# A change to a kernel

A Trainium2 kernel in Tile. Each change is traced through the code before it is run; then its result is given, and at the end why.

## The inputs

From the reference program:

~~~python
D_MODEL = 1024
BATCH = 1
SEQ = 512
DEPTH = 2
CHUNK = 64
Q_BLOCK = 128
PLE_DIM = 256
D_FF = 2816
CONV_DIM = 512
CONV_GROUPS = 8
CONV_K = 3
N_HEADS = 8
NOPE_DIM = 128
ROPE_DIM = 64
V_DIM = 128
Q_LORA = 384
KV_LORA = 256
ROPE_THETA = 10000.0
EPS = 1e-6
QK_DIM = NOPE_DIM + ROPE_DIM
ATTN_SCALE = QK_DIM ** -0.5
IN_SPLITS = (CONV_DIM, CONV_DIM, CONV_DIM, Q_LORA, KV_LORA, ROPE_DIM, D_MODEL, D_MODEL)
IN_COLS = sum(IN_SPLITS)
kernel_name = "hybrid_conv_mla_macaron_ple_trunk"
_drawn_inputs = setup_inputs
def setup_inputs(seed: int = 0) -> dict:
    key = jax.random.key(seed)
    ks = jax.random.split(key, 24)
    f32 = jnp.float32
    def w(k, shape, fan_in):
        return jax.random.normal(k, shape, f32) * (fan_in ** -0.5)
    def gain(k, shape):
        return 1.0 + 0.05 * jax.random.normal(k, shape, f32)
    x = jax.random.normal(ks[0], (BATCH, SEQ, D_MODEL), f32)
    p = jax.random.normal(ks[1], (DEPTH, BATCH, SEQ, PLE_DIM), f32)
    offset = jax.random.randint(ks[2], (BATCH, 1), 0, 4096, dtype=jnp.int32)
    positions = offset + jnp.arange(SEQ, dtype=jnp.int32)[None, :]
    return {
        "x": x,
        "p": p,
        "positions": positions,
        "ffn1_norm": gain(ks[3], (DEPTH, D_MODEL)),
        "ffn1_w_gu": w(ks[4], (DEPTH, D_MODEL, 2 * D_FF), D_MODEL),
        "ffn1_w_down": w(ks[5], (DEPTH, D_FF, D_MODEL), D_FF),
        "mix_norm": gain(ks[6], (DEPTH, D_MODEL)),
        "w_in": w(ks[7], (DEPTH, D_MODEL, IN_COLS), D_MODEL),
        "conv_w": w(ks[8], (DEPTH, CONV_K, CONV_DIM), CONV_K),
        "w_conv_out": w(ks[9], (DEPTH, CONV_DIM, D_MODEL), CONV_DIM),
        "q_norm": gain(ks[10], (DEPTH, Q_LORA)),
        "kv_norm": gain(ks[11], (DEPTH, KV_LORA)),
        "w_uq": w(ks[12], (DEPTH, Q_LORA, N_HEADS * QK_DIM), Q_LORA),
        "w_ukv": w(ks[13], (DEPTH, KV_LORA, N_HEADS * (NOPE_DIM + V_DIM)), KV_LORA),
        "w_mla_out": w(ks[14], (DEPTH, N_HEADS * V_DIM, D_MODEL), N_HEADS * V_DIM),
        "w_o": w(ks[15], (DEPTH, D_MODEL, D_MODEL), D_MODEL),
        "ffn2_norm": gain(ks[16], (DEPTH, D_MODEL)),
        "ffn2_w_gu": w(ks[17], (DEPTH, D_MODEL, 2 * D_FF), D_MODEL),
        "ffn2_w_down": w(ks[18], (DEPTH, D_FF, D_MODEL), D_FF),
        "ple_norm": gain(ks[19], (DEPTH, D_MODEL)),
        "w_ple_gate": w(ks[20], (DEPTH, D_MODEL, D_MODEL), D_MODEL),
        "w_ple_proj": w(ks[21], (DEPTH, PLE_DIM, D_MODEL), PLE_DIM),
        "final_norm": gain(ks[22], (D_MODEL,)),
    }
def setup_inputs(seed=0):
    import zlib
    import numpy as np
    out = dict(_drawn_inputs(seed))
    spreads = {}
    factors = {'q_norm': 8.0, 'kv_norm': 8.0, 'ple_norm': 5.139}
    for name, (base, spread) in spreads.items():
        noise = np.random.default_rng([zlib.crc32(name.encode()), seed]).standard_normal(out[name].shape)
        drawn = base * np.exp(spread * noise) if base else spread * noise
        out[name] = __import__('jax').numpy.asarray(drawn.astype(out[name].dtype))
    for name, factor in factors.items():
        out[name] = (out[name] * factor).astype(out[name].dtype)
    return out
~~~

## The kernel

This version passes the check below. Parts that the changes do not touch are left out, as marked.

~~~python
import math
from contextlib import ExitStack, nullcontext
import concourse.bass as bass
import concourse.tile as tile
from concourse import mybir
from concourse._compat import with_exitstack
from concourse.masks import make_identity
F32 = mybir.dt.float32
F32R = mybir.dt.float32r
I32 = mybir.dt.int32
AF = mybir.ActivationFunctionType
ALU = mybir.AluOpType
AX = mybir.AxisListType
P = 128
CHUNK = 64
N_HEADS = 8
NOPE = 128
ROPE = 64
VD = 128
EPS = 1e-6
ROPE_THETA = 10000.0
SCALE = float((NOPE + ROPE) ** -0.5)
TWO_PI_PARTS = (6.28125, 0.001922607421875, 1.2695789337158203e-05, 3.958120942115784e-09, 1.0231815394945443e-11)
N_BIG = 44
N_PAIR = 8
N_RAW = 10
N_WH = 4
class Stream:
    def __init__(self, nc, src, sp, wp):
        self.nc, self.src, self.sp, self.wp = nc, src, sp, wp
        self.halves = []
        self.tiles = None
        self.ahead = []
    def buffer(self, name):
        return self.sp.tile([P, 1024], F32, tag="st", name=name)
    def raw(self, tiles, step=1024, between=(), first=None):
        i = len(self.halves)
        self.halves.append(tiles)
        st = self.buffer(f"st{i}")
        for j, c in enumerate(range(0, 1024, step)):
            (first if first and c == 0 else self.nc.sync).dma_start(out=st[:, c:c + step], in_=self.src[i][:, c:c + step])
            for x in between[j] if between else ():
                self.nc.sync.dma_start(**x)
        return st
    def load_ahead(self, between, first=None):
        tiles = []
        self.ahead.append((tiles, self.raw(tiles, 512, between, first), 512))
    def split(self, src, step=1024):
        i = self.n_split = getattr(self, "n_split", -1) + 1
        hi = self.wp.tile([P, 1024], F32R, tag="wh", name=f"wh{i}")
        lo = self.wp.tile([P, 1024], F32R, tag="wl", name=f"wl{i}")
        for c in range(0, 1024, step):
            w = slice(c, c + step)
            if i == c == 0:
                self.nc.vector.tensor_copy(hi[:, w], src[:, w])
            else:
                self.nc.scalar.copy(hi[:, w], src[:, w])
            self.nc.vector.tensor_tensor(lo[:, w], src[:, w], hi[:, w].bitcast(F32), ALU.subtract)
        return hi, lo
    def close(self):
        self.tiles = None
    def fill(self):
        return 0 if self.tiles is None else len(self.tiles) % 8
    def fits(self, n):
        return self.fill() + n <= 8
    def pairs_fit(self, n, after):
        return all((self.fill() + after + 2 * i) % 8 < 7 for i in range(n))
    def get(self, *tiles):
        c = self.fill()
        assert self.fits(len(tiles))
# ... lines 71 to 79 left out
        return self.hi[:, w], self.lo[:, w]
    def halves_of(self, *tiles):
        h, l = self.get(*tiles)
        h3, l3 = (a.rearrange("p (k c) -> p k c", c=P) for a in (h, l))
        self.nc.scalar.copy(l3[:, :, :P // 2], h3[:, :, :P // 2].bitcast(F32))
        self.nc.gpsimd.memset(h3[:, :, P // 2:].bitcast(F32), 0.0)
        return l, h
    def kept(self, tiles, buffer):
        res = []
        st = self.raw(tiles)
        for c in range(0, 1024, 512):
            hi, lo = buffer(f"kh{c}", F32R), buffer(f"kl{c}", F32R)
            self.nc.scalar.copy(hi, st[:, c:c + 512])
            self.nc.vector.tensor_tensor(lo, st[:, c:c + 512], hi.bitcast(F32), ALU.subtract)
            res.append((hi, lo))
        return res
    def wide(self, name, l, k, f):
        return [(name, l, k * P, f * 512 + i * P) for i in range(4)]
    def col(self, name, l, c, rows, r0=0):
        return [(name, l, r0 + k * P, c) for k in range(rows // P)]
class Quad:
    def __init__(self, W, quarters):
        self.W = W
        for q in ("a11", "a21", "a22", "a12"):
            setattr(self, q, W.raw(quarters[q]))
    def part(self, j):
        W = self.W
        tt = W.nc.vector.tensor_tensor
        if j == 1:
            return W.split(self.a11)
        if j == 2:
            return W.split(self.a12)
        if j == 4:
            return W.split(self.a22)
        if j == 3:
            tt(self.a12, self.a12, self.s, ALU.subtract)
            return W.split(self.a12)
        if j == 6:
            tt(self.a11, self.a11, self.a21, ALU.subtract)
            self.s = W.buffer("s")
            tt(self.s, self.a22, self.a11, ALU.subtract)
            return W.split(self.s)
        if j == 5:
            tt(self.a21, self.a21, self.a22, ALU.add)
            return W.split(self.a21)
        return W.split(self.a11)
class HiLo(tuple):
    pair = None
def pack(halves, n_halves, arrays):
    import numpy as np
    out = np.zeros((n_halves, P, 8, P), np.float32)
    for i, tiles in enumerate(halves):
        for j, (name, l, r, c) in enumerate(tiles):
            a = arrays[name][l]
            cs = (c,) if isinstance(c, int) else c
            w = P // len(cs)
            for n, c0 in enumerate(cs):
                out[i, :, j, n * w:(n + 1) * w] = a[r:r + P, c0:c0 + w]
    return out.reshape(n_halves, P, 8 * P)
@with_exitstack
def trunk_kernel(ctx, tc, dims, x, p, positions, gains, rope_c, final_row, weights, out):
    nc = tc.nc
    S, D, DEPTH, PD, DFF, CONV, QL, KL = dims
    KD = D // P
    NT = S // P
    assert S == 512
    cp = ctx.enter_context(tc.tile_pool(name="cp", bufs=1))
    gp = ctx.enter_context(tc.tile_pool(name="gp", bufs=N_BIG))
    sp = ctx.enter_context(tc.tile_pool(name="sp", bufs=N_RAW))
    wp = ctx.enter_context(tc.tile_pool(name="wp", bufs=N_WH))
    ep = ctx.enter_context(tc.tile_pool(name="ep", bufs=4))
    rp = ctx.enter_context(tc.tile_pool(name="rp", bufs=2))
    xp = ctx.enter_context(tc.tile_pool(name="xp", bufs=N_PAIR))
    W = Stream(nc, weights, sp, wp)
    def G(name, dt=F32):
        return gp.tile([P, S], dt, tag="g", name=name)
    class Banks:
        def __init__(self):
            self.scope, self.n = None, 0
        def close(self):
            if self.scope is not None:
                self.scope.close()
            self.scope = ExitStack()
            self.n += 1
        def pool(self, name, bufs):
            return self.scope.enter_context(tc.tile_pool(name=f"{name}{self.n}", bufs=bufs, space=bass.MemoryType.PSUM,
                                                         reuse_waits="tile"))
        def eight(self):
            self.close()
            self.single = self.pool("mp", 8)
        def paired(self):
            self.close()
            self.chain, self.seeded, self.single = self.pool("bp", 2), self.pool("ap", 1), self.pool("mp", 2)
    banks = Banks()
    ctx.callback(lambda: banks.scope.close())
    def PS(name):
        return banks.single.tile([P, 512], F32, tag="mm", name=name)
    def two(pool, name):
        return pool.tile([P, 1024], F32, tag="bb", name=name).rearrange("p (w t) -> p w t", t=512)
    def PB(name):
        return two(banks.chain, name)
    def PA(name):
        return two(banks.seeded, name)
    def halves(t):
        return [t[:, 0, :], t[:, 1, :]]
    def X(name):
        t = xp.tile([P, 1024], F32R, tag="x", name=name).rearrange("p (a t) -> p a t", t=S)
        v = HiLo((t[:, 0, :], t[:, 1, :]))
        v.pair = t
        return v
    def split(src, name, scale=None, paired=False):
        v = X(name) if paired else (G(name + "h", F32R), G(name + "l", F32R))
        split_to(*v, src, scale)
        return v
    def split_to(hi, lo, src, scale=None):
        if scale is None:
            nc.scalar.copy(hi, src)
            return nc.vector.tensor_tensor(lo, src, hi.bitcast(F32), ALU.subtract)
        else:
            nc.scalar.activation(hi, src, AF.Copy, scale=scale)
            return nc.vector.scalar_tensor_tensor(lo, src, scale, hi.bitcast(F32), ALU.mult, ALU.subtract)
    def mm3(ps, w, v, first, last, seeded=False):
        (wh, wl), (vh, vl) = w, v
        nc.tensor.matmul(ps, wh, vh, start=first, stop=False, skip_group_check=seeded)
        nc.tensor.matmul(ps, wh, vl, start=False, stop=False, skip_group_check=seeded)
        return nc.tensor.matmul(ps, wl, vh, start=False, stop=last, skip_group_check=seeded)
    def proj(tiles, vs, name, ps=None):
        ps = PS(name) if ps is None else ps
        o = ps[:, :vs[0][0].shape[1]]
        for k, (t, v) in enumerate(zip(tiles, vs)):
            proj.last = mm3(o, W.get(t), v, k == 0, k == len(tiles) - 1)
        return ps
    def projs(cols_, vs, pss, part_by_part=False):
        for k, (vh, vl) in enumerate(vs):
            ws = [W.get(tiles[k]) for tiles in cols_]
            if k == 0 and part_by_part:
                for ps, (wh, _) in zip(pss, ws):
                    nc.tensor.matmul(ps, wh, vh, start=True, stop=False)
                for ps, (_, wl) in zip(pss, ws):
                    nc.tensor.matmul(ps, wl, vh, start=False, stop=False)
                for ps, (wh, _) in zip(pss, ws):
                    nc.tensor.matmul(ps, wh, vl, start=False, stop=False)
                continue
            for ps, w in zip(pss, ws):
                mm3(ps, w, (vh, vl), k == 0, k == len(vs) - 1)
        return pss
    ones = cp.tile([P, P], F32R, tag="ones", name="ones")
    nc.vector.memset(ones.bitcast(F32), 1.0)
    cols = cp.tile([P, gains.shape[1]], F32, tag="cols", name="cols")
    nc.sync.dma_start(out=cols, in_=gains)
    ident = cp.tile([P, P], F32, tag="ident", name="ident")
    make_identity(nc, ident)
    eps_t = cp.tile([P, 1], F32, tag="eps", name="eps_t")
    nc.vector.memset(eps_t, EPS)
    hpi = cp.tile([P, 1], F32, tag="hpi", name="hpi")
# ... lines 235 to 237 left out
    for nm, layers, width in (("ffn1", DEPTH, D), ("mix", DEPTH, D), ("ffn2", DEPTH, D), ("ple", DEPTH, D),
                              ("q", DEPTH, QL), ("kv", DEPTH, KL), ("conv", 3 * DEPTH, CONV)):
# ... lines 240 to 242 left out
    assert r0 == gains.shape[1]
    def gain(nm, l, k):
        c = col_at[nm, l] + k
        return cols[:, c:c + 1]
    h = [cp.tile([P, S], F32, tag=f"h{k}", name=f"h{k}") for k in range(KD)]
    class Squares:
        def __init__(self, name):
            self.name, self.acc = name, None
        def add(self, t):
            w = t.shape[1]
            if self.acc is None:
                self.acc = G(self.name + "acc")[:, :w]
                nc.scalar.activation(self.acc, t, AF.Square)
                return
            sq = G(self.name + "sq")[:, :w]
            nc.scalar.activation(sq, t, AF.Square)
            nc.vector.tensor_tensor(self.acc, self.acc, sq, ALU.add)
        def parts(self):
            return split(self.acc, self.name + "a")
    def rms(acc, n, name, scale=1.0, ps=None):
        ah, al = acc
        ps = PS(name + "ps") if ps is None else ps
        nc.tensor.matmul(ps, ones, ah, start=True, stop=False)
        nc.tensor.matmul(ps, ones, al, start=False, stop=True)
        r, t, ms = (rp.tile([P, S], F32, tag=g, name=name + w) for g, w in (("r", "r"), ("w", "t"), ("w", "ms")))
        nc.scalar.activation(r, ps, AF.Abs_reciprocal_sqrt, scale=1.0 / n, bias=eps_t)
        nc.scalar.activation(t, r, AF.Square)
        nc.scalar.activation(ms, ps, AF.Identity, scale=1.0 / n, bias=eps_t)
        nc.vector.scalar_tensor_tensor(t, t, -0.5 * scale, ms, ALU.mult, ALU.mult)
        nc.vector.scalar_tensor_tensor(r, t, 1.5 * scale, r, ALU.add, ALU.mult)
        return r
    def normed(nm, l, name, after=None, paired=True):
        xs, sq = [], Squares(name)
        for k in range(KD):
            xs.append(split(h[k], f"{name}x{k}", gain(nm, l, k), paired))
            sq.add(h[k])
            if after:
                after(k, xs)
        return xs, sq.parts()
    banks.paired()
    x_loads = [dict(out=h[k], in_=x[k * P:(k + 1) * P, :]) for k in range(KD)]
    for k in range(0, KD, 2):
        W.load_ahead(((x_loads[k],), (x_loads[k + 1],)), nc.scalar if k == 0 else None)
    warm = cp.tile([P, 1], F32, tag="warm", name="warm")
    nc.scalar.activation(warm, eps_t, AF.Copy)
    idle, one = PA("idle"), ones.bitcast(F32)
    for i in range(8):
        nc.tensor.matmul(idle[:, 0, :P], one, one, start=True, stop=True)
    nc.tensor.matmul(idle[:, 1, :].rearrange("p (a t) -> p a t", t=P), one, one.unsqueeze(1).to_broadcast([P, 4, P]),
                     start=True, stop=True)
    pt_w = [max(2, NT - j) * P for j in range(NT)]
    pt_z = [pt_w[j] - (NT - j) * P for j in range(NT)]
    def turned_tiles(name):
        out = []
        bufs = [W.buffer(f"{name}pt{i}").bitcast(F32R) for i in range(3)]
        for p_ in "hl":
            t = [b[:, (p_ == "l") * S:][:, :S] for b in bufs]
            t = [t[0], t[1][:, :pt_w[1]], t[2][:, :pt_w[2]], t[2][:, pt_w[2]:]]
            for j in range(NT):
                if pt_z[j]:
                    nc.vector.memset(t[j][:, :pt_z[j]].bitcast(F32), 0.0)
            out.append(t)
        return out
    cosT = cp.tile([P, S], F32, tag="cosT", name="cosT")
    sinT = cp.tile([P, S], F32, tag="sinT", name="sinT")
    def rotary():
        rc = cp.tile([P, 2], F32, tag="rc", name="rc")
        nc.scalar.dma_start(out=rc, in_=rope_c)
        pos_i = gp.tile([P, S], I32, tag="g", name="pos_i")
        nc.scalar.dma_start(out=pos_i, in_=positions.to_broadcast([P, S]))
        ang = G("ang")
        nc.vector.tensor_copy(ang, pos_i)
        yield
        nc.vector.tensor_scalar(ang, ang, rc[:, 0:1], None, ALU.mult)
        yield
        turns, big, sml = G("turns"), G("turn_b"), G("turn_s")
        magic = float(1.5 * 2 ** 23)
        nc.vector.tensor_scalar(turns, ang, 1.0 / (2 * math.pi), None, ALU.mult)
        yield
        nc.vector.tensor_scalar(big, turns, 2.0 ** -15, magic, ALU.mult, ALU.add)
        yield
        nc.vector.tensor_scalar(big, big, magic, None, ALU.subtract)
        yield
        nc.vector.scalar_tensor_tensor(turns, big, -(2.0 ** 15), turns, ALU.mult, ALU.add)
        yield
        nc.vector.tensor_scalar(sml, turns, magic, None, ALU.add)
        yield
        nc.vector.tensor_scalar(sml, sml, magic, None, ALU.subtract)
        yield
        c2 = TWO_PI_PARTS
        yield
        for n_, c_ in ((big, c2[0] * 2 ** 15), (big, c2[1] * 2 ** 15), (sml, c2[0]), (big, c2[2] * 2 ** 15), (sml, c2[1]),
                       (big, c2[3] * 2 ** 15), (sml, c2[2]), (big, c2[4] * 2 ** 15), (sml, c2[3])):
            nc.vector.scalar_tensor_tensor(ang, n_, -c_, ang, ALU.mult, ALU.add)
            yield
        nc.vector.tensor_scalar(big, ang, 1.0 / (2 * math.pi), magic, ALU.mult, ALU.add)
        yield
        nc.vector.tensor_scalar(big, big, magic, None, ALU.subtract)
        yield
        for c_ in c2[:3]:
            nc.vector.scalar_tensor_tensor(ang, big, -c_, ang, ALU.mult, ALU.add)
            yield
        lim = 3.1415925
        nc.vector.tensor_scalar(ang, ang, lim, -lim, ALU.min, ALU.max)
        yield
        nc.vector.scalar_tensor_tensor(big, ang, -1.0, ang, ALU.mult, ALU.min)
        yield
        nc.scalar.activation(cosT, big, AF.Sin, bias=hpi)
        nc.scalar.activation(sinT, ang, AF.Sin, scale=rc[:, 1:2])
    class Halved:
        def __init__(self, nm, l, name):
            self.nm, self.l, self.name = nm, l, name
            self.ys = {p_: [] for p_ in range(1, 8)}
            self.half = {}
        @staticmethod
        def both(v, at):
            return v[0][:, at], v.pair[:, :, at]
        def row(self, j, xs):
            self.own(j, xs)
            self.other(j, xs)
        def own(self, j, xs):
            H = S // 2
            left, right = slice(0, H), slice(H, S)
            x, t = G(f"{self.name}x{j}"), G(f"{self.name}t{j}")
            nc.scalar.mul(x, h[j], gain(self.nm, self.l, j))
            nc.vector.tensor_tensor(t[:, left], x[:, right], x[:, left], ALU.subtract)
            th, tl = G(f"{self.name}t{j}h", F32R), G(f"{self.name}t{j}l", F32R)
            self.ys[1].append(self.both(xs[j], left))
            self.ys[5].append((th[:, left], tl[:, left]))
            self.half[j] = x, t, th, tl
        def other(self, j, xs):
            H = S // 2
            left, right = slice(0, H), slice(H, S)
            k = j + KD // 2
            x, t, th, tl = self.half.pop(j)
            y, u = G(f"{self.name}y{j}"), G(f"{self.name}u{j}")
            nc.scalar.mul(y, h[k], gain(self.nm, self.l, k))
            nc.vector.tensor_tensor(t[:, right], y[:, right], x[:, right], ALU.subtract)
            nc.vector.tensor_tensor(u[:, left], t[:, right], x[:, left], ALU.add)
            nc.vector.tensor_tensor(u[:, right], y[:, left], u[:, left], ALU.subtract)
            split_to(th, tl, t)
            self.ys[7].append((th[:, right], tl[:, right]))
            for p_, at in ((2, left), (3, right)):
                self.ys[p_].append(self.both(xs[k], at))
            for p_, at in ((6, left), (4, right)):
                v = G(f"{self.name}u{j}_{p_}", F32R).rearrange("p (a t) -> p a t", t=H)
                split_to(v[:, 0, :], v[:, 1, :], u[:, at])
                self.ys[p_].append((v[:, 0, :], v))
    class Sevens:
        H = S // 2
        def __init__(self, w, l, name, ys, columns, done):
            self.w, self.l, self.name, self.ys, self.columns, self.done = w, l, name, ys, columns, done
            self.todo = {}
            self.narrow_first = ()
        def quad(self, n):
            if n not in self.todo:
                cs = self.columns(n)
                quarters = {f"a{a_ + 1}{b_ + 1}": [(self.w, self.l, (4 * b_ + k) * P, c) for k in range(4) for c in cs[a_]]
                            for a_ in range(2) for b_ in range(2)}
                self.todo[n] = {"w": Quad(W, quarters)}
            return self.todo[n]
        def tile(self, n, what):
            return G(f"{self.name}{n}{what}").rearrange("p (w t) -> p w t", t=self.H)
        def joint(self, ps, d, j):
            hi, lo = d["w"].part(j)
            at = [slice(i * P, (i + 1) * P) for i in range(8)]
            def wide(last):
                for k, (_, pair) in enumerate(self.ys[j]):
                    for w in range(2):
                        nc.tensor.matmul(ps[:, w, :].rearrange("p (a t) -> p a t", t=self.H), hi[:, at[2 * k + w]], pair,
                                         start=j == 1 and k == 0, stop=last and k == 3, skip_group_check=True)
            def narrow(last):
                for k, (vh, _) in enumerate(self.ys[j]):
                    for w in range(2):
                        nc.tensor.matmul(ps[:, w, :self.H], lo[:, at[2 * k + w]], vh, start=False, stop=last and k == 3,
                                         skip_group_check=True)
            parts = (narrow, wide) if j in self.narrow_first else (wide, narrow)
            for i, part in enumerate(parts):
                part(i == 1)
        def product(self, ps, d, j):
            hi, lo = d["w"].part(j)
            for k, (vh, vl) in enumerate(self.ys[j]):
                for w in range(2):
                    at = slice((2 * k + w) * P, (2 * k + w + 1) * P)
                    for i, (a_, b_) in enumerate(((hi, vh), (hi, vl), (lo, vh))):
                        nc.tensor.matmul(ps[:, w, :], a_[:, at], b_, start=False, stop=k == 3 and i == 2, skip_group_check=True)
        def seed(self, n, what):
            d = self.todo[n]
            d[what] = PA(f"{self.name}{n}{what}")
            nc.scalar.copy(d[what].rearrange("p w t -> p (w t)"), d["b"].rearrange("p w t -> p (w t)"))
        def out(self, n, ps, f, c):
            t = self.tile(n, f"o{f}{c}")
            nc.scalar.copy(t, ps[:, :, self.H:])
            nc.vector.tensor_tensor(t, ps[:, :, :self.H], t, ALU.add)
            self.done(n, f, c, t, t)
        def step(self, n, j):
            d, H = self.quad(n), self.H
            if j == 1:
                d["b"] = PB(f"{self.name}{n}b")
                self.joint(d["b"], d, j)
                self.seed(n, "a")
            elif j == 2:
                self.joint(d["a"], d, j)
                self.out(n, d.pop("a"), 0, 0)
            elif j == 6:
                self.joint(d["b"], d, j)
                self.seed(n, "d")
            elif j == 5:
                self.product(d["d"][:, :, H:], d, j)
                d["c5"] = self.tile(n, "c5")
                nc.scalar.copy(d["c5"], d["d"][:, :, H:])
            elif j == 7:
                self.product(d["b"][:, :, :H], d, j)
                t = d.pop("c5")
                nc.vector.tensor_tensor(t, d["b"][:, :, :H], t, ALU.add)
                self.done(n, 1, 1, t, t)
            elif j == 3:
                self.joint(d["d"], d, j)
                self.out(n, d.pop("d"), 0, 1)
            else:
                self.joint(d["b"], d, j)
                self.out(n, d.pop("b"), 1, 0)
    def ffn(l, nm, name, first=False, beside=iter(()), early=2):
        H = S // 2
        nf = DFF // P
        W.close()
        acts = {}
        ys = Halved(nm, l, name)
        n_whole = 4 if first else 2
        n0 = n_whole // 2
        def finish(n, f, c, src, t):
            i = 2 * n + f
            at = slice(c * H, (c + 1) * H)
            nc.vector.tensor_tensor(t, src, r[:, at].unsqueeze(1).to_broadcast([P, 2, H]), ALU.mult)
            nc.scalar.activation(t[:, 0, :], t[:, 0, :], AF.Silu)
            whole = i in acts
            if not whole:
                acts[i] = G(f"{name}an{i}")
            nc.vector.tensor_tensor(acts[i][:, at], t[:, 1, :], t[:, 0, :], ALU.mult)
            if whole:
                acts[i] = split(acts[i], f"{name}a{i}")
        sevens = Sevens(nm + "_w_gu", l, name, ys.ys, lambda n: [[c + (2 * n + a_) * P for c in (0, DFF)] for a_ in range(2)],
                        finish)
        step = sevens.step
        if not first:
            sevens.narrow_first = (3, 4, 6)
        def early_rows(k, xs):
            if 0 <= k - KD // 2 < early:
                ys.row(k - KD // 2, xs)
        xs, acc = normed(nm, l, name, early_rows)
        pss, pds = {}, {}
        def activate(f):
            g, u = G(f"{name}gn{f}"), G(f"{name}un{f}")
            pg, pu = pss.pop(f)
            nc.vector.tensor_tensor(g, pg, r, ALU.mult)
            nc.scalar.activation(g, g, AF.Silu)
            nc.vector.tensor_tensor(u, pu, r, ALU.mult)
            done = nc.vector.tensor_tensor(u, u, g, ALU.mult)
            acts[f] = split(u, f"{name}a{f}")
            return done.ins
        def down(m, f0, f1, ps=None, last=True, first_=True):
            ps = PS(f"{name}pd{f0}_{m}") if ps is None else ps
            if first_:
                nc.scalar.mul(ps, h[m], 2.0)
            for f in range(f0, f1):
                mm3(ps, W.get((nm + "_w_down", l, f * P, m * P)), acts[f], False, last and f == f1 - 1, True)
            if last:
                nc.scalar.mul(h[m], ps, 0.5)
            return ps
        np_ = nf // 2
        f_last = (np_ - 3) // 2 * 4
        downs = []
        def fill():
            if downs:
                m, f0 = downs.pop(0)
                down(m, f0, f0 + 4)
        def next_quad(n):
            for i, j in enumerate((1, 4, None, 2, 6, None, 5, 7, 3, None, None)):
                next(beside, None)
                if j is None:
                    if i < 9 or downs and downs[0][1] < f_last:
                        fill()
                    continue
                step(n if j == 4 else n + 1, j)
                if j == 6 and n % 2:
                    downs.extend((m, 2 * n - 2) for m in range(KD))
        cs = [[W.col(nm + "_w_gu", l, c + f * P, D) for c in (0, DFF)] for f in range(n_whole)]
        def whole(f):
            return halves(PB(f"{name}p{f}"))
        def norm():
            return rms(acc, D, name, ps=halves(PA(name + "ps"))[0])
        f = n_whole - 1
        if first:
            pss[0], pss[1] = whole(0), whole(1)
            projs(cs[0] + cs[1], xs, pss[0] + pss[1], True)
            r = norm()
            ys.row(0, xs)
            ys.row(1, xs)
            activate(0)
            pss[2] = [PS(f"{name}p{w}2") for w in "gu"]
            projs(cs[2], xs, pss[2])
            second = activate(1)
            ys.own(2, xs)
            ys.own(3, xs)
            step(n0, 1)
            pss[3] = whole(3)
            proj(cs[3][0], xs, None, pss[3][0])
            ys.other(2, xs)
            ys.other(3, xs)
            activate(2)
            with tc.issue_after(proj.last.ins), tc.issue_after(second):
                step(n0, 2)
            proj(cs[3][1], xs, None, pss[3][1])
            with tc.issue_after(proj.last.ins), tc.issue_after(second):
                step(n0, 6)
            activate(3)
            downs.extend((m, 0) for m in range(KD))
            fill()
            with tc.issue_after(second):
                step(n0, 5)
                step(n0, 7)
                step(n0, 3)
            sevens.narrow_first = (3, 4, 6)
            for _ in range(2):
                fill()
        else:
            pss[0] = whole(0)
            projs(cs[0], xs, pss[0])
            r = norm()
            for j in range(early, KD // 2):
                ys.row(j, xs)
            activate(0)
            step(n0, 1)
            pss[1] = [proj(cs[1][0], xs, f"{name}pg1")]
            step(n0, 2)
            step(n0, 6)
            pss[1].append(proj(cs[1][1], xs, f"{name}pu1"))
            step(n0, 5)
            activate(1)
            step(n0, 7)
            step(n0, 3)
        fill()
        for n in range(n0, np_ - 1):
            next_quad(n)
        f0 = f_last
        left = [m for m in range(KD) if (m, f0) in downs]
        assert len(left) == len(downs)
        spare = PA(f"{name}pd")[:, 0, :]
        for m in left[:3]:
            pds[m] = down(m, f0, f0 + 4, spare if len(pds) == 2 else None, last=False)
            if len(pds) == 1:
                step(np_ - 1, 4)
        for _ in beside:
            pass
        for m in left[3:4] + [m for m in range(KD) if m not in left[3:4]]:
            if m in left[3:]:
                down(m, f0, nf, PB(f"{name}pb")[:, 0, :] if m == left[3] else None)
            else:
                down(m, f0 + 4, nf, pds.get(m), first_=m not in pds)
    def rope(src, cos, sin, name):
        t1, t2 = G(name + "t1"), G(name + "t2")
        for a in range(0, P, 64):
            for o, i in ((a, a + 32), (a + 32, a)):
                nc.scalar.copy(t2[o:o + 32, :], src[i:i + 32, :])
        nc.vector.tensor_tensor(t1, src, cos, ALU.mult)
        nc.vector.tensor_tensor(t2, t2, sin, ALU.mult)
        nc.vector.tensor_tensor(t1, t1, t2, ALU.add)
        return t1
    def mixer(l):
        name = f"m{l}"
        W.close()
        xs, acc = normed("mix", l, name)
# ... lines 615 to 630 left out
        ys = Halved("mix", l, name)
# ... lines 632 to 637 left out
        gates = [None] * (2 * KD)
        def take(n, f, c, src, t):
            at = slice(c * (S // 2), (c + 1) * (S // 2))
            if n == 0:
                for w in range(2):
                    nc.vector.tensor_tensor(lats[2 * f + w][:, at], src[:, w, :], r[:, at], ALU.mult)
                return
            nc.vector.tensor_tensor(t, src, r[:, at].unsqueeze(1).to_broadcast([P, 2, S // 2]), ALU.mult)
            for w in range(2):
                i = 4 * (n - 1) + 2 * f + w
                if gates[i] is None:
                    gates[i] = G(f"{name}g{i}")
                nc.scalar.activation(gates[i][:, at], t[:, w, :], AF.Sigmoid)
        def columns(n):
            c0 = o_gc + 4 * (n - 1) * P
            cs = [o_kv, o_kv + P, o_q, o_q + P] if n == 0 else [c0 + i * P for i in range(4)]
            return [cs[:2], cs[2:]]
        step = Sevens("w_in", l, name + "g", ys.ys, columns, take).step
        def latents(ts, nm):
            sq = Squares(name + nm)
            for t in ts:
                sq.add(t)
            return sq
        def lat_norm(ts, sq, nm, scale=1.0):
            rl = rms(sq.parts(), len(ts) * P, name + nm, scale)
            for k, t in enumerate(ts):
                nc.vector.scalar_tensor_tensor(t, t, gain(nm, l, k), rl, ALU.mult, ALU.mult)
        yc = []
        def conv_out(m):
            ps = proj(W.col("w_conv_out", l, m * P, CONV), yc, f"{name}cop{m}")
            nc.vector.tensor_tensor(gates[m], ps, gates[m], ALU.mult)
# ... lines 669 to 706 left out
        class Pair:
            def __init__(self, pr):
                self.n = f"{name}h{pr}"
                self.heads = (2 * pr, 2 * pr + 1)
                self.turned, self.q2, self.kn, self.qn, self.v, self.vw = None, {}, {}, {}, [], None
            def q_rope(self):
                ps = proj(W.col("w_uq", l, tuple(hd * (NOPE + ROPE) + NOPE for hd in self.heads), QL), qc, self.n + "qr")
                self.turned = rope(ps, cosT, sinT, self.n + "qr")
            def q_parts(self):
                for t in range(2):
                    q2 = self.q2[t] = G(f"{self.n}qr{t}", F32R)
                    own, oth = slice(t * 64, t * 64 + 64), slice(64 - t * 64, 128 - t * 64)
                    nc.scalar.copy(q2[own, :], self.turned[own, :])
                    nc.vector.tensor_tensor(q2[oth, :], self.turned[own, :], q2[own, :].bitcast(F32), ALU.subtract)
            def key(self, t, ps=None):
                ps = proj(W.col("w_ukv", l, self.heads[t] * 256, KL), kvc, f"{self.n}kn{t}", ps)
                self.kn[t] = split(ps, f"{self.n}kn{t}")
            def query(self, t, ps=None):
                ps = proj(W.col("w_uq", l, self.heads[t] * (NOPE + ROPE), QL), qc, f"{self.n}qn{t}", ps)
                self.qn[t] = split(ps, f"{self.n}qn{t}")
            def value_weights(self, nxt):
                if nxt and self.vw is None and W.fill() % 4 == 0:
                    hds = self.heads + nxt.heads
                    self.vw = [W.get(*(("w_ukv", l, k * P, hd * 256 + NOPE) for hd in hds)) for k in range(KL // P)]
            def values(self, tb, nxt):
                ps = PS(f"{self.n}v{tb}")
                tok = slice(tb * P, (tb + 1) * P)
                for k, (vh, vl) in enumerate(self.vw):
                    ch, cl = kvc[k][0][:, tok], kvc[k][1][:, tok]
                    nc.tensor.matmul(ps, ch, vh, start=k == 0, stop=False)
                    nc.tensor.matmul(ps, ch, vl, start=False, stop=False)
                    nc.tensor.matmul(ps, cl, vh, start=False, stop=k == len(self.vw) - 1)
                v = split(ps, f"{self.n}v{tb}")
                self.v.append((v, 0))
                nxt.v.append((v, 2 * VD))
            def keys_queries(self, nxt=None, turned=None, pss=((None, None), (None, None))):
                for t in range(2):
                    self.value_weights(nxt)
                    self.key(t, pss[0][t])
                    if t:
                        self.q_parts()
                    self.value_weights(nxt)
                    self.query(t, pss[1][t])
                    if t == 0 and turned:
                        turned()
                self.value_weights(nxt)
                assert self.vw or not nxt
# ... lines 754 to 756 left out
        def conv_outs(n):
            for m in outs[:n]:
                conv_out(m)
            del outs[:n]
# ... lines 761 to 784 left out
        def scores(pr, t, qk):
# ... lines 786 to 788 left out
            sm = ep.tile([P, 16], F32, tag="sm", name=n + "sm")
# ... lines 790 to 808 left out
        def turn(pr, t, e):
            n = f"{name}t{pr}{t}"
            for j in range(NT):
                ps = PS(f"{n}t{j}")
                for i in range(j, NT):
                    nc.tensor.transpose(ps[:, i * P:(i + 1) * P], e[i][:, j * P:(j + 1) * P], ident)
                z = pt_z[j]
                split_to(pt_h[j][:, z:], pt_l[j][:, z:], ps[:, j * P:])
        def mix_v(pr, t, qk):
            n = f"{name}o{pr}{t}"
            ps = PS(n + "av")
            for j in range(NT):
                (vh, vl), c = qk.v[j]
                c += t * VD
                o = ps[:, S - pt_h[j].shape[1]:]
                nc.tensor.matmul(o, vh[:, c:c + VD], pt_h[j], start=j == 0, stop=False)
                nc.tensor.matmul(o, vh[:, c:c + VD], pt_l[j], start=False, stop=False)
                nc.tensor.matmul(o, vl[:, c:c + VD], pt_h[j], start=False, stop=j == NT - 1)
            return split(ps, n + "o", paired=True)
        mla_cols = [W.col("w_mla_out", l, m * P, N_HEADS * VD) for m in range(KD)]
        mla_ps = []
        def mla_part(m, k0, k1):
            if k0 == 0:
                mla_ps.append(PS(f"{name}mop{m}"))
            for k in range(k0, k1):
                mm3(mla_ps[m], W.get(mla_cols[m][k]), heads[k], k == 0, k == N_HEADS - 1)
        pt_h, pt_l = turned_tiles(name)
        heads = []
        NP = N_HEADS // 2
# ... lines 838 to 847 left out
        for pr in range(NP):
            qk = pairs[pr]
            if pr + 1 < NP:
# ... lines 851 to 860 left out
                for tb in range(NT if after else 0):
                    nxt.values(tb, after)
                es = es_n
            else:
                for t in range(2):
                    turn(pr, t, es[t])
                    mla_part(t, 0, N_HEADS - 2)
                    heads.append(mix_v(pr, t, qk))
        mla_part(2, 0, N_HEADS - 2)
        merged = []
        for m in range(KD):
            mla_part(m, N_HEADS - 2 if m < 3 else 0, N_HEADS)
            t = m_b[m]
            nc.vector.tensor_tensor(t, mla_ps[m], t, ALU.mult)
            nc.vector.tensor_tensor(t, t, m_a[m], ALU.add)
            merged.append(split(t, f"{name}mg{m}"))
        banks.paired()
        for m in range(KD):
            ps = proj(W.col("w_o", l, m * P, D), merged, f"{name}wop{m}")
            nc.vector.tensor_tensor(h[m], ps, h[m], ALU.add)
    def ple_parts(l, name):
        pt = []
        for k in range(PD // P):
            t = G(f"{name}pi{k}")
            nc.sync.dma_start(out=t, in_=p[l, k * P:(k + 1) * P, :])
            pt.append(split(t, f"{name}p{k}"))
        return pt
    def ple(l):
        name = f"e{l}"
        pt = ple_parts(l, name)
        xs, acc = normed("ple", l, name, paired=False)
        pss = []
        def add(m):
            pg, pp = pss[m]
            g = rp.tile([P, S], F32, tag="w", name=f"{name}g{m}")
            nc.vector.tensor_tensor(g, pg, r, ALU.mult)
            nc.scalar.activation(g, g, AF.Sigmoid)
            nc.vector.tensor_tensor(g, pp, g, ALU.mult)
            nc.vector.tensor_tensor(h[m], h[m], g, ALU.add)
# ... lines 900 to 909 left out
    def rms_cols(ss, n, name, bias=None):
        fr = cp.tile([P, 16], F32, tag=name, name=name)
        ms, r, t = (fr[:, 4 * j:4 * j + n] for j in range(3))
        first = nc.scalar.activation(r, ss, AF.Abs_reciprocal_sqrt, scale=1.0 / D, bias=eps_t if bias is None else bias)
        nc.vector.tensor_scalar(ms, ss, 1.0 / D, EPS if bias is None else bias, ALU.mult, ALU.add)
        nc.vector.tensor_tensor(t, r, r, ALU.mult)
        nc.vector.scalar_tensor_tensor(t, t, -0.5, ms, ALU.mult, ALU.mult)
        nc.vector.scalar_tensor_tensor(r, t, 1.5, r, ALU.add, ALU.mult)
        return r, first.ins
    def ple_last(l):
        name = f"e{l}"
        pt = ple_parts(l, name)
        NF = D // 512
        rows = [G(f"fg{f}") for f in range(NF)]
        for f in range(NF):
            nc.sync.dma_start(out=rows[f], in_=final_row[:, f * 512:(f + 1) * 512].to_broadcast([P, 512]))
        def toks(t):
            return slice(t * P, (t + 1) * P)
        def mm3w(o, v, t, w, first, last):
            (vh, vl), (wh, wl) = v, w
            nc.tensor.matmul(o, vh[:, toks(t)], wh, start=first, stop=False)
            nc.tensor.matmul(o, vh[:, toks(t)], wl, start=False, stop=False)
            nc.tensor.matmul(o, vl[:, toks(t)], wh, start=False, stop=last)
        def all_tokens(w_name, f, vs, nm, after=None, pss=None):
            pss = pss or [PS(f"{name}{nm}{f}_{t}") for t in range(NT)]
            for k, v in enumerate(vs):
                w = W.get(*W.wide(w_name, l, k, f))
                for t in range(NT):
                    mm3w(pss[t], v, t, w, k == 0, k == len(vs) - 1)
                if after:
                    after(k)
            return pss
        def inputs(f, pss=None):
            res = []
            for t, ps in enumerate(all_tokens("w_ple_proj", f, pt, "pp", pss=pss)):
                o = G(f"{name}in{f}_{t}")
                nc.scalar.copy(o, ps)
                res.append(o)
            return res
        hT = {}
        def turn(t, f, keep=False):
            ps = PS(f"{name}t{t}_{f}")
            for c in range(4):
                nc.tensor.transpose(ps[:, c * P:(c + 1) * P], h[4 * f + c][:, toks(t)], ident)
            hT[t, f] = ps
            if keep:
                hT[t, f] = G(f"{name}h{t}_{f}")
                nc.scalar.copy(hT[t, f], ps)
        sums = cp.tile([P, 4 * NT], F32, tag="sums", name="sums")
        done = {}
        def add(t, f, ps, at=slice(0, 512), part=None):
            g = G(f"{name}g{t}_{f}")[:, at]
            w = at.stop - at.start
            gate = nc.scalar.activation(g, ps[:, :w], AF.Sigmoid, scale=r[:, t:t + 1])
            if (t, f) not in done:
                done[t, f] = G(f"{name}d{t}_{f}")
            o = done[t, f][:, at]
            nc.vector.tensor_tensor(g, g, ins[f][t][:, at], ALU.mult)
            nc.vector.tensor_tensor(o, hT[t, f][:, at], g, ALU.add)
            sq = G(f"{name}sq{t}_{f}")[:, at]
            i = NT * (f if part is None else part) + t
            nc.vector.scalar_tensor_tensor(sq, o, 1.0, o, ALU.mult, ALU.mult, accum_out=sums[:, i:i + 1])
            return g, gate
        def table(g):
            nc.scalar.activation(warm, g[:, 0:1], AF.Abs_reciprocal_sqrt)
        def store(t, f, src, dma):
            dma.dma_start(out=out[t * P:(t + 1) * P, f * 512:(f + 1) * 512], in_=src)
        def scaled(t, f, rt):
            o = done[t, f]
            nc.vector.scalar_tensor_tensor(o, o, rt, rows[f], ALU.mult, ALU.mult)
            store(t, f, o, nc.sync)
        def scaled_by_act(t, f, rt, dma):
            nc.scalar.activation(hg[t], hg[t], AF.Copy, scale=rt)
            store(t, f, hg[t], dma)
        xs, sq = [], Squares(name)
# ... lines 985 to 990 left out
        kept, tiles = [], sum((W.wide("w_ple_gate", l, k, 1) for k in range(KD)), [])
        def between(k):
            if k >= 4:
                kept.extend(W.kept([tiles.pop(0) for _ in range(8)], G))
            if 4 <= k < 7:
                turn(k - 4, 0, True)
            if k == 3:
                between.ss = PS(name + "ss")
                for t in range(NT):
                    nc.tensor.matmul(between.ss[:, t:t + 1], sq.acc[:, toks(t)], ones[:, 0:1].bitcast(F32),
                                     start=t == 0, stop=t == NT - 1, skip_group_check=True)
        pss = all_tokens("w_ple_gate", 0, xs, "pg", between)
        r, _ = rms_cols(between.ss[:, :NT], NT, name + "r")
# ... lines 1004 to 1012 left out
        for t in range(NT):
            n = 2 if t == NT - 1 else 1
            H = 512 // n
# ... lines 1016 to 1030 left out
            if t == NT - 1:
                table(g)
                nc.vector.tensor_tensor(first, first, second, ALU.add)
                nc.vector.tensor_scalar(first, first, 1.0 / D, EPS, ALU.mult, ALU.add)
                rt, _ = rms_cols(third, 1, f"fr{t}", first)
                scaled(t, 1, rt)
                scaled_by_act(t, 0, rt, nc.scalar)
                continue
            nc.vector.tensor_tensor(first, first, second, ALU.add)
            rt, table_in = rms_cols(first, n_t, f"fr{t}")
            for i in range(n_t):
                scaled(ts.start + i, 1, rt[:, i:i + 1])
            if t == 1:
                r01 = rt
                nc.vector.tensor_scalar(hg[1], hg[1], rt[:, 1:2], None, ALU.mult)
                store(1, 0, hg[1], nc.sync)
    for l in range(DEPTH):
        ffn(l, "ffn1", f"a{l}", l == 0, rotary() if l == 0 else iter(()), 2 if l else 0)
        mixer(l)
        ffn(l, "ffn2", f"b{l}")
        (ple_last if l == DEPTH - 1 else ple)(l)
    return W.halves
_WEIGHTS = ["ffn1_w_gu", "ffn1_w_down", "w_in", "w_conv_out", "w_uq", "w_ukv", "w_mla_out", "w_o",
            "ffn2_w_gu", "ffn2_w_down", "w_ple_gate", "w_ple_proj"]
def kernel(**inputs):
    import numpy as np
    import concourse.bacc as bacc
    from concourse.bass_utils import run_bass_kernel_spmd
    ins = {k: np.asarray(v) for k, v in inputs.items()}
    x = ins["x"]
    S, D = x.shape[1:]
    DEPTH, PD = ins["p"].shape[0], ins["p"].shape[3]
    dims = (S, D, DEPTH, PD, ins["ffn1_w_down"].shape[1], ins["conv_w"].shape[2],
            ins["q_norm"].shape[1], ins["kv_norm"].shape[1])
    def as_cols(a):
        return a.reshape(-1, P).T
# ... lines 1067 to 1081 left out
    args = [nc.dram_tensor(n, a.shape, mybir.dt.from_np(a.dtype), kind="ExternalInput").ap()
            for n, a in arrays.items()]
    args.append(nc.dram_tensor("in_weights", (n_halves, P, 8 * P), F32, kind="ExternalInput").ap())
    out = nc.dram_tensor("out_0", (S, D), F32, kind="ExternalOutput").ap()
    with tile.TileContext(nc) as tc:
        halves = trunk_kernel(tc, dims, *args, out)
# ... lines 1088 to 1092 left out
~~~

## The check

Each version is built for the chip and then run in the instruction-level simulator with its race detector on. The run must end, and the outputs must be finite and agree with the reference within bounds. A version can fail by a data race, a semaphore race, a deadlock, NaN or inf, wrong values, a read of memory that it has not written, or a refusal by the build. The simulator fills memory that was never written with NaN and refuses most reads of bytes that still belong to an earlier tile. Tile gives a tile its slot at its first write; tiles of one tag take their slots in the order in which the code first writes them, while other ready work may be reordered; a deadlock over slots is found when the kernel is built.

## Change 1, to the kernel above

~~~diff
--- before.py
+++ after.py
@@ -102,9 +102,25 @@
         self.W = W
         for q in ("a11", "a21", "a22", "a12"):
             setattr(self, q, W.raw(quarters[q]))
+        self.ready, self.summed = {}, False
+    def early(self, split):
+        tt = self.W.nc.vector.tensor_tensor
+        self.ready[1] = split(self.a11)
+        self.ready[2] = split(self.a12)
+        tt(self.a11, self.a11, self.a21, ALU.subtract)
+        self.s = self.W.buffer("s")
+        tt(self.s, self.a22, self.a11, ALU.subtract)
+        self.ready[6] = split(self.s)
+        tt(self.a12, self.a12, self.s, ALU.subtract)
+        tt(self.a21, self.a21, self.a22, ALU.add)
+        self.summed = True
     def part(self, j):
         W = self.W
         tt = W.nc.vector.tensor_tensor
+        if j in self.ready:
+            return self.ready.pop(j)
+        if self.summed:
+            return W.split({3: self.a12, 4: self.a22, 5: self.a21, 7: self.a11}[j])
         if j == 1:
             return W.split(self.a11)
         if j == 2:
@@ -123,6 +139,13 @@
             tt(self.a21, self.a21, self.a22, ALU.add)
             return W.split(self.a21)
         return W.split(self.a11)
+class Pieces:
+    def __init__(self, tiles):
+        self.tiles = tiles
+    def __getitem__(self, key):
+        rows, c = key
+        i, start = divmod(c.start, 512)
+        return self.tiles[i][rows, start:start + c.stop - c.start]
 class HiLo(tuple):
     pair = None
 def pack(halves, n_halves, arrays):
@@ -271,10 +294,10 @@
         nc.vector.scalar_tensor_tensor(t, t, -0.5 * scale, ms, ALU.mult, ALU.mult)
         nc.vector.scalar_tensor_tensor(r, t, 1.5 * scale, r, ALU.add, ALU.mult)
         return r
-    def normed(nm, l, name, after=None, paired=True):
-        xs, sq = [], Squares(name)
-        for k in range(KD):
-            xs.append(split(h[k], f"{name}x{k}", gain(nm, l, k), paired))
+    def normed(nm, l, name, after=None, paired=True, order=range(8)):
+        xs, sq = [None] * KD, Squares(name)
+        for k in order:
+            xs[k] = split(h[k], f"{name}x{k}", gain(nm, l, k), paired)
             sq.add(h[k])
             if after:
                 after(k, xs)
@@ -462,13 +485,14 @@
             else:
                 self.joint(d["b"], d, j)
                 self.out(n, d.pop("b"), 1, 0)
-    def ffn(l, nm, name, first=False, beside=iter(()), early=2):
+    halfway = (0, 4, 1, 5, 2, 6, 3, 7)
+    def ffn(l, nm, name, first=False, beside=iter(()), early=2, quads=False):
         H = S // 2
         nf = DFF // P
         W.close()
         acts = {}
         ys = Halved(nm, l, name)
-        n_whole = 4 if first else 2
+        n_whole = 4 if first else 0 if quads else 2
         n0 = n_whole // 2
         def finish(n, f, c, src, t):
             i = 2 * n + f
@@ -489,7 +513,12 @@
         def early_rows(k, xs):
             if 0 <= k - KD // 2 < early:
                 ys.row(k - KD // 2, xs)
-        xs, acc = normed(nm, l, name, early_rows)
+        if quads:
+            def pieces(src):
+                parts = [split(src[:, c:c + 512], f"{name}q{c}") for c in (0, 512)]
+                return Pieces([a for a, _ in parts]), Pieces([b for _, b in parts])
+            sevens.quad(0)["w"].early(pieces)
+        xs, acc = normed(nm, l, name, early_rows, order=halfway if quads else range(KD))
         pss, pds = {}, {}
         def activate(f):
             g, u = G(f"{name}gn{f}"), G(f"{name}un{f}")
@@ -514,8 +543,11 @@
         downs = []
         def fill():
             if downs:
-                m, f0 = downs.pop(0)
-                down(m, f0, f0 + 4)
+                m, f0, f1 = downs.pop(0)
+                down(m, f0, f1)
+                if f1 - f0 < 4 and downs:
+                    m, f0, f1 = downs.pop(0)
+                    down(m, f0, f1)
         def next_quad(n):
             for i, j in enumerate((1, 4, None, 2, 6, None, 5, 7, 3, None, None)):
                 next(beside, None)
@@ -523,9 +555,10 @@
                     if i < 9 or downs and downs[0][1] < f_last:
                         fill()
                     continue
-                step(n if j == 4 else n + 1, j)
-                if j == 6 and n % 2:
-                    downs.extend((m, 2 * n - 2) for m in range(KD))
+                if n or j != 1 or not quads:
+                    step(n if j == 4 else n + 1, j)
+                if j == 6 and (n % 2 or quads and n == 0):
+                    downs.extend((m, max(2 * n - 2, 2 if quads and n else 0), 2 * n + 2) for m in range(KD))
         cs = [[W.col(nm + "_w_gu", l, c + f * P, D) for c in (0, DFF)] for f in range(n_whole)]
         def whole(f):
             return halves(PB(f"{name}p{f}"))
@@ -556,7 +589,7 @@
             with tc.issue_after(proj.last.ins), tc.issue_after(second):
                 step(n0, 6)
             activate(3)
-            downs.extend((m, 0) for m in range(KD))
+            downs.extend((m, 0, 4) for m in range(KD))
             fill()
             with tc.issue_after(second):
                 step(n0, 5)
@@ -565,6 +598,15 @@
             sevens.narrow_first = (3, 4, 6)
             for _ in range(2):
                 fill()
+        elif quads:
+            step(0, 1)
+            r = rms(acc, D, name)
+            for j in range(early, KD // 2):
+                ys.row(j, xs)
+            step(0, 2)
+            step(1, 1)
+            for j in (6, 5, 7, 3):
+                step(0, j)
         else:
             pss[0] = whole(0)
             projs(cs[0], xs, pss[0])
@@ -585,7 +627,7 @@
         for n in range(n0, np_ - 1):
             next_quad(n)
         f0 = f_last
-        left = [m for m in range(KD) if (m, f0) in downs]
+        left = [m for m in range(KD) if (m, f0, f0 + 4) in downs]
         assert len(left) == len(downs)
         spare = PA(f"{name}pd")[:, 0, :]
         for m in left[:3]:
@@ -875,7 +917,7 @@
             nc.vector.tensor_tensor(t, t, m_a[m], ALU.add)
             merged.append(split(t, f"{name}mg{m}"))
         banks.paired()
-        for m in range(KD):
+        for m in halfway:
             ps = proj(W.col("w_o", l, m * P, D), merged, f"{name}wop{m}")
             nc.vector.tensor_tensor(h[m], ps, h[m], ALU.add)
     def ple_parts(l, name):
@@ -1047,7 +1089,7 @@
     for l in range(DEPTH):
         ffn(l, "ffn1", f"a{l}", l == 0, rotary() if l == 0 else iter(()), 2 if l else 0)
         mixer(l)
-        ffn(l, "ffn2", f"b{l}")
+        ffn(l, "ffn2", f"b{l}", early=3, quads=True)
         (ple_last if l == DEPTH - 1 else ple)(l)
     return W.halves
 _WEIGHTS = ["ffn1_w_gu", "ffn1_w_down", "w_in", "w_conv_out", "w_uq", "w_ukv", "w_mla_out", "w_o",
~~~

### Trace

1. Hunks in order.
 - `Quad.early` performs all five in-place sums on the `st` buffers at once and keeps products 1, 2 and 6 in `ready`. `part` serves from `ready`, or splits an already summed quarter.
 - `Pieces` indexes two [P,512] `g` tiles as one 1024-column tile.
 - `normed` takes `order` and fills `xs` by index.
 - `ffn` gains `quads`: `n_whole` 0, `n0` 0, and 12 `g` tiles for the pieces.
 - `downs` entries become (m, f0, f1), and `fill` may take two short ones.
 - `next_quad(0)` skips its j = 1.
 - A new opening branch orders the steps of quads 0 and 1 (pools `bp`, `ap`, `mp`, tags `wh`, `wl`).
 - `left` matches three fields. The `w_o` loop runs in `halfway` order. Both ffn2 calls use `early=3, quads=True`.

2. Does `early` compute the same quarters? Products 1 and 2 split a11 and a12 untouched. Then a11 becomes a11−a21, s becomes a22−a11, product 6 splits s, a12 becomes a12−s, and a21 becomes a21+a22. The later splits are 3: a12, 4: a22, 5: a21, 7: a11. The old `part` in the order 1, 2, 6, 5, 7, 3, 4 gives the same arrays. `s` is written by its `tt` before `split(s)` reads it. Equal.

3. `Pieces` operands: `at[2*k+w]` runs 0:128, ..., 896:1024. `divmod(512, 512)` gives tile 1, start 0; 896 gives tile 1, start 384, end 512. No slice crosses 512. Only `joint` takes products 1, 2 and 6, and it indexes with a (rows, slice) pair. The tiles are F32R in SBUF, written by `split_to`, which is legal for TensorE. `W.split` tiles still serve 5 and 7.

4. `g` space: 12 piece tiles, plus four lasting tiles per row (th, tl and two v tiles, 16 over four rows), plus the square sums and short-lived ones, against 44 slots. The 16 `merged` tiles end at the `w_o` projections, which precede the rows. No shortage shows here.

5. `order=halfway`: callback k = 4 comes after xs[0] and xs[4] exist, k = 5 after 1 and 5, and k = 6 after 2 and 6. `row(0)`, `row(1)` and `row(2)` read entries already set. The squares are a sum, so their order matters only to rounding. The `w_o` loop writes each h[m] once, and nothing there indexes by position. These hold.

6. How many rows exist at `step(0, 1)`? `early_rows` accepts 0 <= k − 4 < 3, so rows 0, 1 and 2. For k = 7 the difference is 3, which is refused. `own(3)` is what appends the fourth item to `ys[1]`, and it runs only in `for j in range(early, KD // 2)`, below `step(0, 1)`. `joint` enumerates the Python list when traced, so k runs 0, 1, 2. The fourth contraction block of product 1 for quad 0 is never issued, and `stop=last and k == 3` is never true. The accumulator `b` and its seeds for a and d lack a 128-row contribution. That is a value fault if the run gets so far: outputs 0,0 and 0,1 and 1,0 and 1,1 of quad 0 all inherit it.

7. Next the PSUM slots. `paired` gives `bp` 2 tiles, `ap` 1 tile and `mp` 2 tiles: 4 + 2 + 2 = 8 banks. `seed` takes its tile from `PA`, so only one seeded tile may live at a time. New order:
 - `step(0, 1)`: 0b takes `bp` slot 0, 0a takes the `ap` slot.
 - `rms(acc, D, name)` uses `PS`, not `PA`, so it does not compete.
 - `step(0, 2)`: joint into 0a, then `out` reads it; 0a may be released.
 - `step(1, 1)`: 1b takes `bp` slot 1; `seed(1, "a")` writes 1a, which takes the only `ap` slot.
 - `step(0, 6)`: joint into 0b, then `seed(0, "d")` wants a new `PA` tile, 0d.
 The last accessor of 1a is `out` in `step(1, 2)`, reached only in `next_quad(0)`, after `step(0, 5)`, `step(0, 7)`, `step(0, 3)` and `step(0, 4)`. First writes of one tag keep code order, so 0d cannot go ahead of 1a.

8. Could the scheduler pull `step(1, 2)` forward and so free 1a? Its `part(2)` belongs to quad 1, which never had `early` called, so it calls `W.split` and needs a `wh` and a `wl` tile; N_WH = 4. The `wh` first writes after `step(1, 1)` are, in code order: 0/5, 0/7, 0/3, 0/4, 1/2. Product 0/6 takes none, being in `ready`. Who can free one?
 - 0/5 is read by matmuls into `d["d"]`, whose seed copy has no slot.
 - 0/7 is read by matmuls into 0b, which must follow the seed copy's read of 0b.
 - 0/3 is read by matmuls into 0d.
 - 0/4 is read by matmuls into 0b, again after that copy.
 These four fill all four slots and none can be released. The fifth, 1/2, needs one of these four released.

9. Does something between them break the cycle? `next_quad(0)` skips j = 1, runs `step(0, 4)`, then a `fill()` with `downs` empty, then `step(1, 2)`. No `PA` tile or release intervenes. The cycle is 0d waits for 1a, 1a waits for the reads in 1/2, 1/2 waits for a `wh` slot, all four are held by 0/5, 0/7, 0/3 and 0/4, and these wait for 0d. In the usual rhythm of `next_quad`, (n+1, 1) seeds a, (n+1, 2) consumes it, and only then does (n+1, 6) seed d, so one slot suffices. Here quad 1's seed sits between quad 0's 2 and 6.

10. The `downs` count: n = 0 appends eight (m, 0, 2), and three fills of two leave 2; the first fill of n = 1 leaves 0. n = 1 appends eight (m, 2, 4), cleared by n = 2. n = 3 appends (m, 4, 8): 5 left, then 1, then 0. The pattern repeats to n = 9, which appends (m, 16, 20), and one unconditional fill leaves 7. `left` is then 7 and the assert holds. acts[0] and acts[1] are complete after `step(0, 4)`, before `step(1, 6)` appends their downs. This part is consistent. Lines of `get` are left out; it takes its weights through `wh` tiles too, which can only add pressure.

11. Weighing: two faults. The missing fourth row would give wrong values, but only in a run. The slot cycle of steps 7 to 9 does not depend on schedule and is met while the kernel is built, so it comes first. The forecast is a deadlock over the single `ap` slot and the four `wh` slots, reported at build.

Verdict before the run: it deadlocks (chance of passing: 2 in 100).

### Result

The version deadlocked.

~~~text
DeadlockException: Deadlock detected!
Tile wh176_7209 (needed by I-7211, InstTensorCopy from kernel.py::57) is waiting for a slot of tag 'wh' of pool 'wp' (bufs=4); all of that tag's slots are held by wh172_7086, wh173_7116, wh174_7149, wh175_7179.
Tile b0pd0_2_7380 (needed by I-7381, InstActivation from kernel.py::535) is waiting for a slot of tag 'mm' of pool 'mp3' (bufs=2); all of that tag's slots are held by b0pd0_0_7261, b0pd0_1_7276.
Tile st142_7428 (needed by I-7429, InstDMACopy from kernel.py::41) is waiting for a slot of tag 'st' of pool 'sp' (bufs=10); all of that tag's slots are held by s_7237, st133_7037, st134_7039, st135_7041, st136_7043, st137_7263, st138_7400, st139_7422, st140_7424, st141_7426.
Tile b00d_7084 (needed by I-7085, InstTensorCopy from kernel.py::455) is waiting for a slot of tag 'bb' of pool 'ap3' (bufs=1); all of that tag's slots are held by b01a_7066.
If the tiles on a line above must be live at the same time, raise bufs= for their tag or give some of them another tag.
  line 1128, in kernel: with tile.TileContext(nc) as tc:
~~~

## Trying a fix

Steps 7 to 9 found it: b00d_7084 awaits the ap3 slot of b01a_7066; wh176_7209, for 1/2, awaits wh172_7086 to wh175_7179. Quad 1's early seed must move behind 0d. Step 6 also holds: row 3 must be owned before product 1.

~~~diff
--- before.py
+++ after.py
@@ -459,9 +459,13 @@
             nc.vector.tensor_tensor(t, ps[:, :, :self.H], t, ALU.add)
             self.done(n, f, c, t, t)
+        def begin(self, n):
+            d = self.quad(n)
+            d["b"] = PB(f"{self.name}{n}b")
+            self.joint(d["b"], d, 1)
         def step(self, n, j):
             d, H = self.quad(n), self.H
             if j == 1:
-                d["b"] = PB(f"{self.name}{n}b")
-                self.joint(d["b"], d, j)
+                if "b" not in d:
+                    self.begin(n)
                 self.seed(n, "a")
             elif j == 2:
@@ -556,6 +560,5 @@
                         fill()
                     continue
-                if n or j != 1 or not quads:
-                    step(n if j == 4 else n + 1, j)
+                step(n if j == 4 else n + 1, j)
                 if j == 6 and (n % 2 or quads and n == 0):
                     downs.extend((m, max(2 * n - 2, 2 if quads and n else 0), 2 * n + 2) for m in range(KD))
@@ -600,10 +603,12 @@
                 fill()
         elif quads:
+            for j in range(early, KD // 2):
+                ys.own(j, xs)
             step(0, 1)
             r = rms(acc, D, name)
             for j in range(early, KD // 2):
-                ys.row(j, xs)
+                ys.other(j, xs)
             step(0, 2)
-            step(1, 1)
+            sevens.begin(1)
             for j in (6, 5, 7, 3):
                 step(0, j)
~~~

Quad 1's product still runs early into the second bp tile, but its seed follows step(0, 3), so 0d takes and leaves the ap slot first. Four rows now feed products 1 and 5. The st count is at most nine before downs. What remains is the g total of 44 and the written-bits of the ap banks, which the norm no longer touches; both look sound, so a pass is likelier than not. Chance of passing: 82 in 100.

The patched version passed the check.

The run confirms that the patched version builds, ends and gives values within bounds; it was not run on a chip. The patch cures the slot cycle. It gives up the early seed of quad 1, yet keeps that quad's early product through `sevens.begin(1)`. `ys.own(j, xs)` before `step(0, 1)` supplies the missing row, but no run tested that hunk alone. The forecast's worries about `g` space and written-bits did not come true.

## Why change 1 failed

The rule is that tiles of one tag are first written in code order, as the check states, so with one `ap` slot a later seed waits for the last read of the seed that holds it, and that read must need nothing that the waiting seed holds up. Here the read of 1a in `step(1, 2)` needed a `wh` slot, and all four were held by splits whose matmuls had to wait for 0d. The slot counts come from the code. In the first kernel, `step(n0, 3)` was traced before `next_quad` seeded the next quad's a, and that order protected these lines. The `mm` and `st` lines of the message are likely consequences queued behind the cycle.

On a chip. The build stops while the instructions are being ordered, so no program exists and nothing reaches a chip.

The trace in hindsight. The forecast of a deadlock was right, and steps 7 to 9 decided it. One detail is false: step 1 speaks of five in-place sums, but `early` issues four `tt` calls, three of them in place and one into the new buffer `s`. Step 2 lists these four correctly, and the verdict does not rest on the count. Recounted: 12 piece tiles, and `downs` leaving 2, 0, 5, 1, 0 and finally 7. Step 10's remark that `get` takes `wh` tiles rests on left-out lines, and the verdict does not need it. Step 6's second fault, only three items in `ys[1]` at `step(0, 1)`, is real in the code, but no run reached it: the build stopped first, and the patched version mends it in the same try. The message does not settle step 4's space estimate; the patched version's pass shows that the `g` slots suffice there.

To carry over. When products of two quads are interleaved over a pool with one slot, list the first writes and last reads of that tag in code order, then count how many tiles of the other tags must be taken before the blocking tile's last read.
